# A change to a kernel

A Trainium2 kernel in raw Bass. Each change is traced through the code before it is run; then its result is given, and at the end why.

## The inputs

From the reference program:

~~~python
D_MODEL = 1024
BATCH = 1
SEQ = 256
DEPTH = 1
N_META = 16
CONV_DIM = 512
CONV_WIDTH = 31
N_HEADS = 8
QK_NOPE_DIM = 64
QK_ROPE_DIM = 32
QK_HEAD_DIM = QK_NOPE_DIM + QK_ROPE_DIM
V_HEAD_DIM = 64
Q_LORA_RANK = 256
KV_LORA_RANK = 128
ROPE_THETA = 10000.0
Q_BLOCK = 128
N_BRANCHES = 2
N_EXPERTS = 32
TOP_K = 4
D_FF = 1024
SWIGLU_LIMIT = 7.0
SWIGLU_ALPHA = 1.702
MOE_BLOCK = 256
NORM_EPS = 1e-6
NEG_INF = -1e30
COLS_CONV = 2 * CONV_DIM
COLS_Q = Q_LORA_RANK
COLS_KV = KV_LORA_RANK + QK_ROPE_DIM
COLS_GATE = N_BRANCHES * D_MODEL
IN_COLS = COLS_CONV + COLS_Q + COLS_KV + COLS_GATE
SPLITS = (COLS_CONV, COLS_CONV + COLS_Q, COLS_CONV + COLS_Q + COLS_KV)
kernel_name = 'hybrid_meta_conv_mla_moe_layer'
_drawn_inputs = setup_inputs
def setup_inputs(seed: int = 0) -> dict:
    key = jax.random.key(seed)
    ks = jax.random.split(key, 32)
    f32 = jnp.float32
    def w(k, shape, fan_in):
        return jax.random.normal(k, shape, f32) * (fan_in ** -0.5)
    def gain(k, shape):
        return 1.0 + 0.02 * jax.random.normal(k, shape, f32)
    def bias(k, shape, s=0.02):
        return s * jax.random.normal(k, shape, f32)
    Dp = DEPTH
    return {
        'x': jax.random.normal(ks[0], (BATCH, SEQ, D_MODEL), f32),
        'meta_tokens': jax.random.normal(ks[1], (N_META, D_MODEL), f32),
        'attn_norm_w': gain(ks[2], (Dp, D_MODEL)),
        'w_in': w(ks[3], (Dp, D_MODEL, IN_COLS), D_MODEL),
        'conv_dw_w': w(ks[4], (Dp, CONV_WIDTH, CONV_DIM), CONV_WIDTH),
        'conv_dw_b': bias(ks[5], (Dp, CONV_DIM)),
        'conv_ln_w': gain(ks[6], (Dp, CONV_DIM)),
        'conv_ln_b': bias(ks[7], (Dp, CONV_DIM)),
        'conv_pw2_w': w(ks[8], (Dp, CONV_DIM, D_MODEL), CONV_DIM),
        'q_a_norm_w': gain(ks[9], (Dp, Q_LORA_RANK)),
        'w_q_b': w(ks[10], (Dp, Q_LORA_RANK, N_HEADS * QK_HEAD_DIM), Q_LORA_RANK),
        'kv_a_norm_w': gain(ks[11], (Dp, KV_LORA_RANK)),
        'w_kv_b': w(ks[12], (Dp, KV_LORA_RANK, N_HEADS * (QK_NOPE_DIM + V_HEAD_DIM)), KV_LORA_RANK),
        'q_norm_w': gain(ks[13], (Dp, QK_HEAD_DIM)),
        'k_norm_w': gain(ks[14], (Dp, QK_HEAD_DIM)),
        'w_o_mla': w(ks[15], (Dp, N_HEADS * V_HEAD_DIM, D_MODEL), N_HEADS * V_HEAD_DIM),
        'gate_b': bias(ks[16], (Dp, COLS_GATE)),
        'w_out': w(ks[17], (Dp, D_MODEL, D_MODEL), D_MODEL),
        'ffn_norm_w': gain(ks[18], (Dp, D_MODEL)),
        'router_w': w(ks[19], (Dp, D_MODEL, N_EXPERTS), D_MODEL),
        'router_b': bias(ks[20], (Dp, N_EXPERTS), 0.01),
        'w_gate_up': w(ks[21], (Dp, N_EXPERTS, D_MODEL, 2 * D_FF), D_MODEL),
        'b_gate_up': bias(ks[22], (Dp, N_EXPERTS, 2 * D_FF)),
        'w_down': w(ks[23], (Dp, N_EXPERTS, D_FF, D_MODEL), D_FF),
        'b_down': bias(ks[24], (Dp, N_EXPERTS, D_MODEL)),
    }
def setup_inputs(seed=0):
    import zlib
    import numpy as np
    out = dict(_drawn_inputs(seed))
    spreads = {}
    factors = {'kv_a_norm_w': 3.008,
     'q_norm_w': 4.393,
     'k_norm_w': 3.296,
     'gate_b': 3.162,
     'b_gate_up': 5.309,
     'b_down': 6.093}
    for name, (base, spread) in spreads.items():
        noise = np.random.default_rng([zlib.crc32(name.encode()), seed]).standard_normal(out[name].shape)
        drawn = base * np.exp(spread * noise) if base else spread * noise
        out[name] = __import__('jax').numpy.asarray(drawn.astype(out[name].dtype))
    for name, factor in factors.items():
        out[name] = (out[name] * factor).astype(out[name].dtype)
    return out
~~~

## The kernel

This version passes the check below. Parts that the changes do not touch are left out, as marked.

~~~python
from contextlib import ExitStack
import numpy as np
import concourse.bass as bass
from concourse import mybir
F32 = mybir.dt.float32
BF16 = mybir.dt.bfloat16
I32 = mybir.dt.int32
U32 = mybir.dt.uint32
ALU = mybir.AluOpType
ACT = mybir.ActivationFunctionType
AX_X = mybir.AxisListType.X
P = 128
D = 1024
KD = D // P
SEQ = 256
META = 16
L = SEQ + META
# ... lines 18 to 21 left out
H = 8
# ... lines 23 to 29 left out
E = 32
TOPK = 4
FF = 1024
SLOTS = 64
EXTRA = SEQ * TOPK // SLOTS
LIMIT, ALPHA = 7.0, 1.702
EPS = 1e-6
# ... lines 37 to 43 stand in the diff
    c[:, C_ONE:C_ONE + P] = 1.0
# ... lines 45 to 49 left out
    for col, first in [(C_RK, 0), (C_RK + 32, 128), (C_RK + 64, 256), (C_RQ, META), (C_RQ + 32, META + 128)]:
# ... lines 51 to 54 left out
def bank_plan():
    plan, turns = {}, [[] for _ in range(8)]
    def add(job, bank, release, value):
        plan[job] = (bank, len(turns[bank]), (release, value))
        turns[bank].append(job)
# ... lines 60 to 70 left out
    for i, (job, release, value) in enumerate(order):
        add(job, (6 + i) % 8, release, value)
    for s in range(2 * H):
        add(("gate", s), 2 + s % 2, "gT_ready", s + 1)
        add(("s", s), 4 + s % 2, "max_ready", s + 1)
        add(("pt", s), 6 + s % 2, "probT_ready", s + 1)
# ... lines 77 to 98 stand in the diff
    ctx = ExitStack()
    with ctx:
# ... lines 101 to 104 left out
        GU, DN, W = 16384, 8192, 12248
        arena = ctx.enter_context(nc.sbuf_tensor("arena", [P, 2 * GU + DN + W], F32))
        psum = ctx.enter_context(nc.psum_tensor("psum", [P, 8, 512], F32))
        def words(at, n):
            return arena[:, at:at + n]
        def grid(at, x, y):
            return words(at, x * y).rearrange("p (x y) -> p x y", x=x)
        A0, B0, D0, W0 = 0, GU, 2 * GU, 2 * GU + DN
        gu = [[words((A0, B0)[i] + 2048 * k, 2048) for k in range(KD)] for i in range(2)]
        dn = [grid(D0 + 2048 * i, 2, 1024) for i in range(4)]
        RING = 6
        win = [grid(A0 + 2048 * s, KD, 256) for s in range(RING)]
        at = A0 + 2048 * RING
        hnT = grid(at, KD, L); at += KD * L
# ... lines 119 to 128 left out
        gT = grid(B0, 16, SEQ)
        mixT = grid(B0 + 4096, KD, SEQ)
        hc = grid(B0 + 6144, CT, PAD + L)
        sqc = grid(B0 + 6144, CT, SEQ)
        half_mix = grid(B0 + 6144, 2, SEQ)
        rsb = words(B0 + 7296, L)
# ... lines 135 to 142 stand in the diff
        v = grid(at, 3, H * VD); at += 3 * H * VD
        wqb = grid(at, 2, H * HD); at += 2 * H * HD
        wkvb = words(at, H * 128)
        rows = grid(B0 + 8192, 2, P)
        wout = grid(B0 + 8192, KD, D)
        const = words(W0, C_END)
        at = W0 + C_END
        par = words(at, R_END); at += R_END
        dw = words(at, TAPS * CT); at += TAPS * CT
# ... lines 152 to 158 stand in the diff
        sig = grid(at, 2, L); at += 2 * L
        tmp = words(at, 2304)
# ... lines 161 to 180 stand in the diff
        a_s = words(at, 512); at += 512
        y_s = words(at, 512); at += 512
# ... lines 183 to 186 left out
        ident, ones = const[:, C_ID:C_ID + P], const[:, C_ONE:C_ONE + P]
        tri, iota = const[:, C_TRI:C_TRI + P], const[:, C_IOTA:C_IOTA + 256]
        def cols(i, n):
            return small[:, i:i + n]
# ... lines 191 to 197 stand in the diff
        rankp, gate, maskt = (cols(i, 64).rearrange("p (t e) -> p t e", t=2) for i in (128, 192, 256))
        ovf = cols(320, 16)
# ... lines 200 to 202 left out
        in_const, in_rows, in_cols = sem("in_const"), sem("in_rows"), sem("in_cols")
        in_x = [sem(f"in_x{t}") for t in range(3)]
        in_win = [sem(f"in_win{s}") for s in range(RING)]
        in_wqb, in_wkvb, in_wo, in_pw2 = sem("in_wqb"), sem("in_wkvb"), sem("in_wo"), sem("in_pw2")
        in_wout, in_res, in_router, in_bias = sem("in_wout"), sem("in_res"), sem("in_router"), sem("in_bias")
        in_gu = [[sem(f"in_gu{i}_{k}") for k in range(KD)] for i in range(2)]
        in_dn = [sem(f"in_dn{i}") for i in range(4)]
        for name in ("cols_clear pads_clear hcpad_clear bias_clear par_ready xss_ready xvar_ready xroot_ready xs_ready hn_ready "
                     "squares kpe_ready lvar_ready lroot_ready lat_ready csig_ready convin_ready v_ready "
# ... lines 212 to 220 stand in the diff
        S = type("Semaphores", (), named)
# ... lines 222 to 224 left out
        piece_at = {name: (i % RING, 32 * (i // RING + 1)) for i, name in enumerate(pieces)}
# ... lines 226 to 233 left out
        def _(sp):
# ... lines 235 to 239 left out
            def load_win(i):
                slot, name = i % RING, pieces[i]
# ... lines 242 to 252 left out
                for to, frm, n in parts:
                    sp.dma_start(win[slot][:, :, to:to + n], src[:, :, frm:frm + n]).then_inc(in_win[slot], 16)
# ... lines 255 to 261 stand in the diff
                         ).then_inc(in_rows, 16)
            for i in range(1, 4):
                load_win(i)
            sp.wait_ge(S.par_ready, 1)
            sp.dma_start(wkvb, a["w_kv_b"][0]).then_inc(in_wkvb, 16)
            sp.dma_start(wqb, a["w_q_b"][0].rearrange("(k p) c -> p k c", p=P)).then_inc(in_wqb, 16)
            for i in range(4, 10):
# ... lines 269 to 274 stand in the diff
                if isinstance(e, int):
# ... lines 276 to 278 left out
                sp.dma_start(gu[i][k], src).then_inc(in_gu[i][k], 16)
            def load_dn(e, i):
                src = weights_dn[e:e + 1] if isinstance(e, int) else weights_dn[bass.ds(e, 1)]
                src = src[:, 2 * i * P:(2 * i + 2) * P, :].rearrange("a (k p) c -> p (a k) c", p=P)
                sp.dma_start(dn[i], src).then_inc(in_dn[i], 16)
            for k in range(2, 6):
# ... lines 285 to 296 stand in the diff
            for i in range(4):
                load_dn(0, i)
# ... lines 299 to 305 stand in the diff
                for k in range(KD):
                    sp.wait_ge(S.gu_done, 8 * (n - 2) + (k + 1))
                    load_gu(n, u, k)
            def next_dn(n):
                for i in range(4):
                    sp.wait_ge(S.dn_done, 4 * (n - 1) + (i + 1))
# ... lines 312 to 333 left out
            for i in range(4):
                sp.wait_ge(S.fin_act if i < 2 else S.fin_dve, i % 2 + 1)
                sp.dma_start(out[0, (i // 2) * P:(i // 2 + 1) * P, (i % 2) * 512:(i % 2 + 1) * 512], ysb[:, i, :]
                             ).then_inc(S.stored, 16)
            sp.wait_ge(S.stored, 64)
        @block.gpsimd
        def _(pool):
            nc.gpsimd.memset(small, 1.0).then_inc(S.cols_clear, 1)
            pool.wait_ge(S.cols_clear, 1)
            with nc.allow_non_contiguous_dma(reason="one value a partition"):
# ... lines 344 to 366 stand in the diff
            def fill(job):
                bank, turn, _ = plan[job]
                if turn:
                    release, value = plan[turns[bank][turn - 1]][2]
                    pe.wait_ge(named[release], value)
# ... lines 372 to 378 stand in the diff
            filled("par", nc.tensor.transpose(b[:, 128:128 + TAPS * CT], rows[0:TAPS * CT, 1, :],
                                              ident[0:TAPS * CT, 0:TAPS * CT]))
            for t in range(3):
                pe.wait_ge(S.xs_ready, t + 1)
                r = TR[t]
                for c in range(2 if t < 2 else 1):
                    b = fill(("hn", t, c))
                    for k in range(4 if t < 2 else 8):
                        kt = 4 * c + k
# ... lines 388 to 391 left out
            def project(b, piece, c0, m, n0, n):
                slot, value = piece_at[piece]
# ... lines 394 to 450 left out
            for t in range(2):
                for c in range(2):
# ... lines 453 to 456 left out
                    filled(("qt", t, c), last)
            def scores(s):
# ... lines 459 to 464 stand in the diff
            def values(s):
                h, t = s // 2, s % 2
                if s % 4 == 0:
                    fill(("ot", s // 4))
                b = psum[64 * (h % 2):64 * (h % 2) + VD, plan[("ot", s // 4)][0], t * P:(t + 1) * P]
                pe.wait_ge(S.probT_ready, s + 1)
                tiles = key_tiles(t)
                for i, (c0, n) in enumerate(tiles):
                    last = mm(b, v[0:n, c0 // P, h * VD:(h + 1) * VD], probT[0:n, s % 2, i * P:(i + 1) * P],
                              start=(i == 0), stop=(i == len(tiles) - 1))
                if s % 4 == 3:
                    filled(("ot", s // 4), last)
# ... lines 477 to 491 stand in the diff
                    last = nc.tensor.transpose(b[0:n, i * P:(i + 1) * P], prob[:, s % 2, c0:c0 + n], ident)
                filled(("pt", s), last)
# ... lines 494 to 510 left out
            pe.wait_ge(S.oT_ready, 4)
            for j in range(4):
                if j == 2:
                    pe.wait_ge(S.lnsq_ready, 1)
                    b = fill("lnvar")[:, 0:SEQ]
                    for c in range(CT):
# ... lines 517 to 556 stand in the diff
            filled("rank", mm(b[:, E:2 * E], ones, maskt[:, 0, :], start=False, stop=True))
# ... lines 558 to 588 stand in the diff
                if not isinstance(n, int) or n:
# ... lines 590 to 595 left out
                last.then_inc(S.gathered, 1)
# ... lines 597 to 623 left out
            def down(n, loads):
                pe.wait_ge(S.aT_ready, n + 1)
                for i in range(4):
# ... lines 627 to 632 left out
                    last.then_inc(S.dn_done, 1)
            def scatter(n, i):
                pe.wait_ge(S.y_ready, n + 1)
                for t in range(2):
                    for c in range(2):
                        last = mm(total(t, c), sT[i][:, 2 * c + t, :], y_s, start=False, stop=False,
                                  skip_group_check=True)
# ... lines 640 to 645 stand in the diff
                    scatter(n - 1, 1 - i)
                if not final:
# ... lines 648 to 655 stand in the diff
                item(2 * it + 2, 0, 16 * it + 32, 32 * it + 48)
            item(E - 1, 1, 16 * (E // 2), 16 * E, final=True)
            scatter(E - 1, 1)
            pe.wait_ge(S.overflow_ready, 1)
# ... lines 660 to 670 left out
        def _(act):
            f = nc.scalar.activation
            def full(job):
                bank, turn, _ = plan[job]
                act.wait_ge(bank_full[bank], turn + 1)
                return psum[:, bank, :]
# ... lines 677 to 722 left out
            f(hs, hs, ACT.Sqrt).then_inc(S.khroot_ready, 1)
            for t in range(2):
                for c in range(2):
                    nc.scalar.copy(q[:, t, c * 384:(c + 1) * 384], full(("qb", t, c))[:, 0:384]
                                   ).then_inc(S.qraw_ready, 1)
# ... lines 728 to 734 stand in the diff
                    n = 4 if t < 2 else 8
                    b = full(("kt", t, c))[0:HD, 0:n * r].rearrange("p (h j) -> p h j", h=n)
                    f(kT[0:HD, 4 * c:4 * c + n, t * P:t * P + r], b, ACT.Copy, scale=knc[0:HD, :]
                      ).then_inc(S.kT_ready, 1)
            act.wait_ge(S.qhvar_ready, 1)
# ... lines 740 to 752 stand in the diff
                n = span(t) // P
                nc.scalar.copy(probT[:, t, 0:n * P], b[:, 0:n * P])
# ... lines 755 to 757 left out
            act.wait_ge(S.gT_ready, 2 * H)
            f(gT[:, 8:16, :], gT[:, 8:16, :], ACT.Sigmoid).then_inc(S.gates_ready, 1)
            act.wait_ge(S.lncent_ready, 1)
            f(sqc, acc, ACT.Square).then_inc(S.lnsq_ready, 1)
            f(gT[:, 0:8, :], gT[:, 0:8, :], ACT.Sigmoid).then_inc(S.gates_ready, 1)
            act.wait_ge(S.lnvar_ready, 1)
            f(rsb2, rsb2, ACT.Sqrt).then_inc(S.lnroot_ready, 1)
            act.wait_ge(S.lny_ready, 1)
            for j in range(CT):
                last = f(acc[:, j, :], acc[:, j, :], ACT.Silu, bias=par[:, R_LNB + j:R_LNB + j + 1],
                         scale=par[:, R_LNW + j:R_LNW + j + 1])
            last.then_inc(S.silu_ready, 1)
# ... lines 770 to 786 stand in the diff
                nc.scalar.copy(xe[i], X.rearrange("p (k s) -> p k s", k=KD)).then_inc(S.xe_ready, 1)
            def turned_out(n, i):
                act.wait_ge(S.turned, n + 1)
                nc.scalar.copy(sT[i], X.rearrange("p (j s) -> p j s", j=4)).then_inc(S.sT_ready, 1)
# ... lines 791 to 793 left out
            def act_out(n):
                act.wait_ge(S.aT_done, n + 1)
                nc.scalar.copy(aT, Y.rearrange("p (c s) -> p c s", c=4)).then_inc(S.aT_ready, 1)
# ... lines 797 to 828 left out
        def _(dve):
            chain = [0]
            tt, ts, stt = nc.vector.tensor_tensor, nc.vector.tensor_scalar, nc.vector.scalar_tensor_tensor
            def link(ins):
                chain[0] += 1
                ins.then_inc(dve_step, 1)
                dve.wait_ge(dve_step, chain[0])
            def full(job):
                bank, turn, _ = plan[job]
                dve.wait_ge(bank_full[bank], turn + 1)
                return psum[:, bank, :]
# ... lines 840 to 854 left out
            def conv_in(j):
                b = full(("ca", j))
                dve.wait_ge(S.csig_ready, j + 1)
                tt(hc[:, j, PAD:], b[:, 0:L], sig[:, j % 2, :], ALU.mult).then_inc(S.convin_ready, 1)
            taps = [(j, k) for j in range(CT) for k in range(TAPS)]
            tap = iter(taps)
            def conv_taps(n):
                for _ in range(n):
# ... lines 863 to 866 left out
                    if k == 0:
                        ins = ts(acc[:, j, :], hc[:, j, 0:SEQ], w, par[:, R_DWB + j:R_DWB + j + 1], ALU.mult, ALU.add)
                    else:
                        ins = stt(acc[:, j, :], hc[:, j, k:k + SEQ], w, acc[:, j, :], ALU.mult, ALU.add)
# ... lines 871 to 877 left out
            ts(rsb2, full("ssq")[:, 0:SEQ], 1.0 / QL, EPS, ALU.mult, ALU.add).then_inc(S.lvar_ready, 1)
            dve.wait_ge(S.lroot_ready, 1)
            link(nc.vector.reciprocal(rsb, rsb))
            stt(ckvn, ckvn, par[:, R_KVA:R_KVA + 1], rsb, ALU.mult, ALU.mult).then_inc(S.lat_ready, 1)
            dve.wait_ge(S.lroot_ready, 2)
            link(nc.vector.reciprocal(rsb2, rsb2))
            for j in range(2):
                last = stt(qnT[:, j, :], qnT[:, j, :], par[:, R_QA + j:R_QA + j + 1], rsb2, ALU.mult, ALU.mult)
            last.then_inc(S.lat_ready, 1)
# ... lines 887 to 893 stand in the diff
                weighted = tmp[:, 0:n * ROPE]
# ... lines 895 to 910 left out
            def head_variance(ss, sq, ready):
                link(nc.vector.tensor_reduce(ss, sq.rearrange("p (g d) -> p g d", d=HD), AX_X, ALU.add))
                ts(ss, ss, 1.0 / HD, EPS, ALU.mult, ALU.add).then_inc(ready, 1)
# ... lines 914 to 917 left out
            dve.wait_ge(S.khroot_ready, 1)
# ... lines 919 to 927 stand in the diff
                    ts(qT[0:HD, 4 * c:4 * c + 4, t * P:(t + 1) * P],
                       full(("qt", t, c))[0:HD, :].rearrange("p (h j) -> p h j", h=4), qnc[0:HD, :], None,
                       ALU.mult).then_inc(S.qT_ready, 1)
# ... lines 931 to 934 left out
            for s in range(2 * H):
                h, t = s // 2, s % 2
                b = full(("s", s))
                first = C_MASK + (P if t == 0 else 0)
# ... lines 939 to 963 left out
            tt(acc, acc, rsb2.unsqueeze(1).to_broadcast([P, CT, SEQ]), ALU.mult).then_inc(S.lny_ready, 1)
            attention_mix(2)
            attention_mix(3)
            dve.wait_ge(S.ymix_ready, 4)
            dve.wait_ge(S.gates_ready, 2)
            for j in range(4):
                b = full(("yc", j)).rearrange("p (i n) -> p i n", i=2)
                if j:
                    dve.wait_ge(S.mix_ready, j)
# ... lines 973 to 998 stand in the diff
            e4 = tk[:, 0:8].rearrange("p (t e) -> p t e", t=2)
# ... lines 1000 to 1037 stand in the diff
                col = slice(e, e + 1) if isinstance(e, int) else bass.ds(e, 1)
                for t in range(2):
# ... lines 1040 to 1042 left out
                nc.vector.tensor_copy(pick[i], ident[:, col].to_broadcast([P, SLOTS])).then_inc(S.built, 1)
            def activations(n):
                dve.wait_ge(S.gu_done, 8 * n + 8)
                ts(g_s, G, LIMIT, None, ALU.min).then_inc(S.g_ready, 1)
                ts(a_s, U, LIMIT, -LIMIT, ALU.min, ALU.max).then_inc(S.a_step, 1)
                dve.wait_ge(S.g_ready, n + 1)
                dve.wait_ge(S.a_step, 2 * n + 1)
                stt(a_s, a_s, 1.0, g_s, ALU.add, ALU.mult).then_inc(S.a_step, 1)
# ... lines 1051 to 1060 stand in the diff
            dve.wait_ge(S.cnt_ready, 1)
# ... lines 1062 to 1111 left out
~~~

## The check

Each version is built for the chip and then run in the instruction-level simulator with its race detector on. The run must end, and the outputs must be finite and agree with the reference within bounds. A version can fail by a data race, a semaphore race, a deadlock, NaN or inf, wrong values, a read of memory that it has not written, or a refusal by the build. The simulator fills memory that was never written with NaN and refuses most reads of bytes that still belong to an earlier tile. The race detector takes semaphore waits and drains, with what follows from them, as order. Queue order serves between TensorE's matmuls and transposes, except in the row-tile case below; on another engine it does not order a compute instruction's write after an earlier compute instruction's read, whatever the distance. It also counts as data races, when nothing orders them, two engines on one PSUM bank and 32-partition quadrant, reads included; two matmuls from different row tiles of one tiling mode into one bank and quadrant; and two Pool instructions in which different Q7 cores both read or both write the same 16 partitions, the cores being counted from each operand's start partition. A wait on an engine's compute instruction covers its earlier compute instructions. Most reads of SBUF or PSUM bytes last written under another tensor's name are refused, padding included.

## Change 1, to the kernel above

~~~diff
--- before.py
+++ after.py
@@ -37,7 +37,7 @@
 NEG = -1e30
 SCALE = float(HD) ** -0.5
 C_ID, C_ONE, C_TRI, C_MASK, C_IOTA, C_RK, C_RQ, C_END = 0, 128, 256, 384, 656, 912, 1008, 1072
-R_ATTN, R_DWB, R_LNW, R_LNB, R_QA, R_KVA, R_GB, R_END = 0, 8, 12, 16, 20, 22, 23, 39
+R_ATTN, R_DWB, R_LNW, R_LNB, R_QA, R_KVA, R_GB, R_FFN, R_END = 0, 8, 12, 16, 20, 22, 23, 39, 47
 def constants():
     c = np.zeros((P, C_END), np.float32)
     c[:, C_ID:C_ID + P] = np.eye(P)
@@ -77,22 +77,23 @@
         if s % 4 == 0:
             add(("ot", s // 4), s // 4 % 2, "oT_ready", s // 4 + 1)
     add("lnmu", 6, "lncent_ready", 1)
+    for j in range(2):
+        add(("ym", j), 4 + j, "ymix_ready", j + 1)
     add("lnvar", 7, "lnvar_ready", 1)
+    for j in range(2, 4):
+        add(("ym", j), [6, 4][j - 2], "ymix_ready", j + 1)
     for j in range(4):
-        add(("ym", j), 2 + j, "ymix_ready", j + 1)
-    for j in range(4):
-        add(("yc", j), [0, 1, 6, 7][j], "mix_ready", j + 1)
+        add(("yc", j), [5, 7, 6, 4][j], "mix_ready", j + 1)
     for t in range(2):
         for c in range(2):
-            add(("ho", t, c), 4 + 2 * t + c, "h1_ready", 2 * t + c + 1)
+            add(("ho", t, c), 2 * t + c, "h1_ready", 2 * t + c + 1)
     for t in range(2):
         for c in range(2):
-            add(("xt", t, c), 2 * t + c, "xnT_ready", 2 * t + c + 1)
-    add("lgt", 4, "lgT_ready", 1)
-    add("lg", 5, "logits_ready", 1)
+            add(("ht", t, c), [5, 7, 6, 4][2 * t + c], "hT_ready", 2 * t + c + 1)
+        add(("lg", t), [5, 7][t], "logits_ready", t + 1)
     add("rank", 6, "rank_ready", 1)
-    add("cnt", 7, "cnt_ready", 1)
-    add("gt", 4, "gateT_ready", 1)
+    add("cnt", 4, "cnt_ready", 1)
+    add("gt", 5, "gateT_ready", 1)
     return plan, turns
 def layer(nc, a, out):
     plan, turns = bank_plan()
@@ -135,8 +136,8 @@
         rsb2 = words(B0 + 7296 + L, SEQ)
         h1 = grid(B0, 2, D)
         xn = grid(B0 + 2048, 2, D)
-        xnT = grid(B0 + 4096, KD, SEQ)
-        rest = grid(B0 + 6144, 2, D)
+        rest = words(B0 + 6144, D)
+        hT = [grid(B0 + 7168, KD, P), grid(B0 + 4096, KD, P)]
         at = B0 + 8192
         q = grid(at, 2, H * HD); at += 2 * H * HD
         kk = grid(at, 3, H * HD); at += 3 * H * HD
@@ -152,7 +153,7 @@
         small = words(at, 384); at += 384
         WB = at
         acc = grid(at, CT, SEQ); at += CT * SEQ
-        xres = grid(at, 2, D)
+        xres = [words(at, D), words(W0 + W - D, D)]
         qT = grid(at, H, SEQ); at += H * SEQ
         kT = grid(at, H, L); at += H * L
         oT = grid(at, 4, SEQ); at += 4 * SEQ
@@ -161,20 +162,21 @@
         prob = grid(at, 2, L)
         probT = grid(at + 2 * L, 2, 384)
         sm = grid(at + 2 * L + 768, 2, L); at += 2304
-        assert at <= W0 + W
+        assert at <= W0 + W - D
         at = WB
         xn3 = words(at, 3072).bitcast(BF16).rearrange("p (t s d) -> p t s d", t=2, s=3); at += 3072
         biasgu = words(at, 2 * FF); at += 2 * FF
         wp = [grid(at + 384 * i, 2, 192) for i in range(2)]; at += 768
         ph = [words(at + 64 * i, 64).bitcast(BF16).rearrange("p (t s) -> p t s", t=2) for i in range(2)]; at += 128
         pick = [words(at + 64 * i, 64) for i in range(2)]; at += 128
-        bdown = words(at, D)
-        xe = [grid(at + 512 * i, KD, SLOTS) for i in range(2)]; at += 1024
-        sT = [grid(at + 512 * i, 4, P) for i in range(2)]; at += 1024
+        xe = [grid(at + 1024 * i, KD, SLOTS) for i in range(2)]
+        sT = [grid(at + 1024 * i + 512, 4, P) for i in range(2)]
+        bdown = words(at + 1024, D); at += 2048
         fnw = words(at, D)
         rwt = grid(at + D, KD, E)
-        lgT = words(at + D + 256, SEQ)
         tk = words(at + D + 512, 512)
+        router_bias = tk[:, 384:384 + E]
+        gateT = tk[:, 128:384]
         g_s = words(at, 512); at += 512
         sg = words(at, 512)
         aT = grid(at, 4, P); at += 512
@@ -191,7 +193,7 @@
         ssx, rsx, knc, qnc, knr, qnr, hs = cols(0, 3), cols(3, 3), cols(6, 1), cols(7, 1), cols(8, 32), cols(40, 32), \
             cols(72, 24)
         mx, nmx, psm, prs = cols(96, 2), cols(98, 2), cols(100, 2), cols(102, 2)
-        rbc, ssh, rsh, ovn = cols(104, 1), cols(105, 2), cols(107, 2), cols(109, 1)
+        ssh, rsh, ovn = cols(105, 2), cols(107, 2), cols(109, 1)
         ovni = cols(110, 1).bitcast(I32)
         hsq, warm = cols(111, 16), cols(127, 1)
         qscale, qnscale = cols(320, 16), cols(336, 16)
@@ -212,9 +214,9 @@
                      "kraw_ready qraw_ready ksq_ready qsq_ready khvar_ready khroot_ready qhvar_ready qhroot_ready k_ready q_ready "
                      "kT_ready qT_ready max_ready exp_ready prob_ready probT_ready gT_ready gates_ready oT_ready conv_ready "
                      "lncent_ready lnsq_ready lnvar_ready lnroot_ready lny_ready silu_ready ymix_ready mix_ready "
-                     "h1_ready h1ss_ready h1var_ready h1root_ready xn_ready xnT_ready hi_ready rest_ready "
-                     "mid_ready split_ready lgT_ready logits_ready top_ready exp4_ready mask_ready rank_ready "
-                     "cnt_ready gate_ready gateT_ready front_done overflow_ready gu_done dn_done built gathered "
+                     "h1_ready h1ss_ready h1var_ready h1root_ready xn_ready hT_ready hi_ready rest_ready pick_clear "
+                     "mid_ready split_ready router_ready vals_ready logits_ready top_ready exp4_ready mask_ready rank_ready "
+                     "cnt_ready gate_ready gateT_ready overflow_ready gu_done dn_done built gathered "
                      "xe_ready turned sT_ready g_ready a_step sg_ready act_ready aT_done aT_ready y_ready scattered "
                      "fin_act fin_dve stored").split():
             sem(name)
@@ -255,7 +257,7 @@
             load_win(0)
             for src, row, n in [("attn_norm_w", R_ATTN, 8), ("conv_dw_b", R_DWB, 4), ("conv_ln_w", R_LNW, 4),
                                 ("conv_ln_b", R_LNB, 4), ("q_a_norm_w", R_QA, 2), ("kv_a_norm_w", R_KVA, 1),
-                                ("gate_b", R_GB, 16)]:
+                                ("gate_b", R_GB, 16), ("ffn_norm_w", R_FFN, 8)]:
                 sp.dma_start(rows[row:row + n, 0, :], a[src][0].rearrange("(r c) -> r c", c=P)
                             ).then_inc(in_rows, 16)
             sp.dma_start(rows[0:TAPS * CT, 1, :], a["conv_dw_w"][0].rearrange("j (c p) -> (j c) p", p=P)
@@ -269,6 +271,7 @@
                 load_win(i)
             sp.dma_start(wo, a["w_o_mla"][0].rearrange("(k p) c -> p k c", p=P)).then_inc(in_wo, 16)
             sp.dma_start(pw2, a["conv_pw2_w"][0].rearrange("(k p) c -> p k c", p=P)).then_inc(in_pw2, 16)
+            sp.dma_start(xres[1], x[P:2 * P, :]).then_inc(in_res, 16)
             for i in range(10, len(pieces)):
                 load_win(i)
             def load_gu(e, i, k):
@@ -285,12 +288,12 @@
                 sp.wait_ge(*piece_used["g", k])
                 load_gu(0, 0, k)
             sp.wait_ge(S.oT_ready, 4)
+            sp.dma_start(xres[0], x[0:P, :]).then_inc(in_res, 16)
             sp.dma_start(wout, a["w_out"][0].rearrange("(k p) c -> p k c", p=P)).then_inc(in_wout, 16)
-            for t in range(2):
-                sp.dma_start(xres[:, t, :], x[t * P:(t + 1) * P, :]).then_inc(in_res, 16)
             sp.dma_start(fnw, a["ffn_norm_w"][0].partition_broadcast(P)
                          ).then_inc(in_router, 16)
             sp.dma_start(rwt, a["router_w"][0].rearrange("(k p) e -> p k e", p=P)).then_inc(in_router, 16)
+            sp.dma_start(router_bias, a["router_b"][0].partition_broadcast(P)).then_inc(in_router, 16)
             for k in (0, 1, 6, 7):
                 load_gu(0, 0, k)
             sp.wait_ge(S.mix_ready, 4)
@@ -299,7 +302,8 @@
             sp.wait_ge(S.h1_ready, 4)
             for k in range(4, 8):
                 load_gu(1, 1, k)
-            sp.wait_ge(S.front_done, 1)
+            sp.wait_ge(S.split_ready, 2)
+            sp.wait_ge(S.logits_ready, 2)
             for k in range(4):
                 load_gu(1, 1, k)
             def next_gu(n, u):
@@ -344,23 +348,20 @@
                 for to, src in [(knc, "k_norm_w"), (qnc, "q_norm_w")]:
                     pool.dma_start(to[0:NOPE, :], a[src][0, 0:NOPE].rearrange("(p a) -> p a", a=1)
                                    ).then_inc(in_cols, 16)
-                pool.dma_start(rbc[0:E, :], a["router_b"][0].rearrange("(p a) -> p a", a=1)).then_inc(in_cols, 16)
             for to, src in [(knr, "k_norm_w"), (qnr, "q_norm_w")]:
                 pool.dma_start(to, a[src][0, NOPE:HD].partition_broadcast(P)
                                ).then_inc(in_cols, 16)
             nc.gpsimd.memset(hc[:, :, 0:PAD], 0.0).then_inc(S.pads_clear, 1)
             pool.wait_ge(S.par_ready, 1)
             nc.gpsimd.memset(kk[:, 2, :], 0.0).then_inc(S.pads_clear, 1)
-            pool.wait_ge(S.h1_ready, 4)
-            pool.dma_start(bdown[0:E, :], a["b_down"][0]).then_inc(in_bias, 16)
-            for t in range(2):
-                pool.wait_ge(S.xn_ready, t + 1)
-                nc.gpsimd.tensor_copy(xn3[:, t, 0, :], xn[:, t, :]).then_inc(S.hi_ready, 1)
-            for t in range(2):
-                pool.wait_ge(S.rest_ready, t + 1)
-                nc.gpsimd.tensor_copy(xn3[:, t, 1, :], rest[:, t, :]).then_inc(S.mid_ready, 1)
+            pool.wait_ge(S.oT_ready, 4)
+            nc.gpsimd.memset(biasgu, 0.0).then_inc(S.bias_clear, 1)
             pool.wait_ge(S.bias_clear, 1)
             pool.dma_start(biasgu[0:E, :], a["b_gate_up"][0]).then_inc(in_bias, 16)
+            pool.wait_ge(S.ymix_ready, 4)
+            for i in range(2):
+                nc.gpsimd.memset(wp[i], 0.0).then_inc(S.pick_clear, 1)
+            pool.dma_start(bdown[0:E, :], a["b_down"][0]).then_inc(in_bias, 16)
         @block.tensor
         def _(pe):
             mm = nc.tensor.matmul
@@ -372,7 +373,7 @@
                 return psum[:, bank, :]
             def filled(job, ins):
                 ins.then_inc(bank_full[plan[job][0]], 1)
-            pe.wait_ge(in_rows, 16 * 8)
+            pe.wait_ge(in_rows, 16 * 9)
             pe.wait_ge(in_const, 16)
             b = fill("par")
             nc.tensor.transpose(b[:, 0:R_END], rows[0:R_END, 0, :], ident[0:R_END, 0:R_END])
@@ -459,6 +460,21 @@
                 h, t = s // 2, s % 2
                 filled(("s", s), mm(fill(("s", s))[:, 0:span(t)], qT[0:HD, h, t * P:(t + 1) * P],
                                     kT[0:HD, h, 0:span(t)], start=True, stop=True))
+            def gate_tile(s, first, last):
+                b = fill(("gate", s)) if first == 0 else psum[:, plan["gate", s][0], :]
+                slot, value = piece_at["g", s // 2]
+                pe.wait_ge(in_win[slot], value)
+                for k in range(first, last):
+                    ins = mm(b[:, 0:SEQ], win[slot][:, k, P * (s % 2):P * (s % 2) + P], hnT[:, k, META:META + SEQ],
+                             start=(k == 0), stop=(k == KD - 1))
+                if last == KD:
+                    filled(("gate", s), ins)
+            def residual(t):
+                pe.wait_ge(in_res, 32 - 16 * t)
+                for c in range(2):
+                    mm(fill(("ho", t, c)), ident, xres[t][:, c * 512:(c + 1) * 512], start=True, stop=False,
+                       skip_group_check=True)
+            gate_tile(0, 0, KD)
             pe.wait_ge(S.kT_ready, 5)
             pe.wait_ge(S.qT_ready, 4)
             scores(0)
@@ -477,15 +493,14 @@
             def key_tiles(t):
                 return [(c0, min(P, span(t) - c0)) for c0 in range(0, span(t), P)]
             for s in range(2 * H):
-                b = fill(("gate", s))[:, 0:SEQ]
-                slot, value = piece_at["g", s // 2]
-                pe.wait_ge(in_win[slot], value)
-                for k in range(KD):
-                    if k == 2 and s:
-                        values(s - 1)
-                    last = mm(b, win[slot][:, k, P * (s % 2):P * (s % 2) + P], hnT[:, k, META:META + SEQ],
-                              start=(k == 0), stop=(k == KD - 1))
-                filled(("gate", s), last)
+                if s + 1 < 2 * H:
+                    gate_tile(s + 1, 0, 2)
+                if s:
+                    values(s - 1)
+                if s + 1 < 2 * H:
+                    gate_tile(s + 1, 2, KD)
+                else:
+                    residual(1)
                 pe.wait_ge(S.prob_ready, s + 1)
                 b = fill(("pt", s))
                 for i, (c0, n) in enumerate(key_tiles(s % 2)):
@@ -517,40 +532,47 @@
                         last = mm(b, ones, sqc[:, c, :], start=(c == 0), stop=(c == CT - 1))
                     filled("lnvar", last)
                 mixer(("ym", j), wo, oT)
+            residual(0)
             pe.wait_ge(in_pw2, 16)
             pe.wait_ge(S.silu_ready, 1)
             for j in range(4):
                 mixer(("yc", j), pw2, acc)
             pe.wait_ge(in_wout, 16)
-            held = {(t, c): fill(("ho", t, c)) for t in range(2) for c in range(2)}
-            for k in range(KD):
-                pe.wait_ge(S.mix_ready, k // 2 + 1)
-                for t in range(2):
+            def total(t, c):
+                return psum[:, 2 * t + c, :]
+            def project_out(t, first, last):
+                for k in range(first, last):
+                    pe.wait_ge(S.mix_ready, k // 2 + 1)
                     for c in range(2):
-                        last = mm(held[t, c], mixT[:, k, t * P:(t + 1) * P], wout[:, k, c * 512:(c + 1) * 512],
-                                  start=(k == 0), stop=(k == KD - 1))
+                        ins = mm(total(t, c), mixT[:, k, t * P:(t + 1) * P], wout[:, k, c * 512:(c + 1) * 512],
+                                 start=False, stop=False, skip_group_check=True)
                         if k == KD - 1:
-                            filled(("ho", t, c), last)
-            for t in range(2):
-                pe.wait_ge(S.xn_ready, t + 1)
+                            filled(("ho", t, c), ins)
+            def turn_state(t):
                 for c in range(2):
-                    b = fill(("xt", t, c))
+                    pe.wait_ge(S.h1_ready, 2 * t + c + 1)
+                    b = fill(("ht", t, c))
                     for k in range(4):
                         kt = 4 * c + k
-                        last = nc.tensor.transpose(b[:, k * P:(k + 1) * P], xn[:, t, kt * P:(kt + 1) * P], ident)
-                    filled(("xt", t, c), last)
-            pe.wait_ge(in_router, 32)
-            pe.wait_ge(S.xnT_ready, 4)
-            b = fill("lgt")[0:E, 0:SEQ]
-            for k in range(KD):
-                last = mm(b, rwt[:, k, :], xnT[:, k, :], start=(k == 0), stop=(k == KD - 1))
-            filled("lgt", last)
-            pe.wait_ge(S.lgT_ready, 1)
-            b = fill("lg")
-            for t in range(2):
-                last = nc.tensor.transpose(b[:, t * E:(t + 1) * E], lgT[0:E, t * P:(t + 1) * P], ident[0:E, 0:E])
-            filled("lg", last)
-            pe.wait_ge(S.mask_ready, 1)
+                        last = nc.tensor.transpose(b[:, k * P:(k + 1) * P], h1[:, t, kt * P:(kt + 1) * P], ident)
+                    filled(("ht", t, c), last)
+            def router(t):
+                pe.wait_ge(S.router_ready, 1)
+                b = fill(("lg", t))[:, 0:E]
+                for k in range(KD):
+                    if k % 4 == 0:
+                        pe.wait_ge(S.hT_ready, 2 * t + k // 4 + 1)
+                    last = mm(b, hT[t][:, k, :], rwt[:, k, :], start=(k == 0), stop=(k == KD - 1))
+                filled(("lg", t), last)
+            project_out(0, 0, KD)
+            project_out(1, 0, 2)
+            turn_state(0)
+            project_out(1, 2, 4)
+            router(0)
+            project_out(1, 4, KD)
+            turn_state(1)
+            router(1)
+            pe.wait_ge(S.mask_ready, 2)
             b = fill("rank")
             mm(b[:, 0:E], tri, maskt[:, 0, :], start=True, stop=True)
             mm(b[:, E:2 * E], tri, maskt[:, 1, :], start=True, stop=False)
@@ -558,31 +580,23 @@
             b = fill("cnt")
             mm(b[:, 0:E], ones, maskt[:, 0, :], start=True, stop=False)
             filled("cnt", mm(b[:, 0:E], ones, maskt[:, 1, :], start=False, stop=True))
-            pe.wait_ge(S.gate_ready, 1)
+            pe.wait_ge(S.gate_ready, 2)
             b = fill("gt")
             for t in range(2):
                 last = nc.tensor.transpose(b[0:E, t * P:(t + 1) * P], gate[:, t, :], ident)
             filled("gt", last)
-            def total(t, c):
-                return psum[:, 2 * t + c, :]
-            for bank in range(4):
+            def free(bank):
                 release, value = plan[turns[bank][-1]][2]
                 pe.wait_ge(named[release], value)
-            for t in range(2):
-                for c in range(2):
-                    mm(total(t, c), ident, h1[:, t, c * 512:(c + 1) * 512], start=True, stop=False,
-                       skip_group_check=True)
-            pe.wait_ge(S.gateT_ready, 1)
-            pe.wait_ge(in_bias, 32)
-            pe.wait_ge(S.split_ready, 2)
-            for t in range(2):
-                for c in range(2):
-                    last = mm(total(t, c), lgT[0:E, t * P:(t + 1) * P], bdown[0:E, c * 512:(c + 1) * 512],
-                              start=False, stop=False, skip_group_check=True)
-            last.then_inc(S.front_done, 1)
-            for bank in range(4, 8):
-                release, value = plan[turns[bank][-1]][2]
-                pe.wait_ge(named[release], value)
+            def down_biases():
+                pe.wait_ge(S.gateT_ready, 1)
+                pe.wait_ge(in_bias, 32)
+                for bank in range(4):
+                    free(bank)
+                for t in range(2):
+                    for c in range(2):
+                        mm(total(t, c), gateT[0:E, t * P:(t + 1) * P], bdown[0:E, c * 512:(c + 1) * 512],
+                           start=False, stop=False, skip_group_check=True)
             G, U, X, Y = (psum[:, bank, :] for bank in range(4, 8))
             def gather(n, i):
                 pe.wait_ge(S.built, n + 1)
@@ -640,6 +654,8 @@
                 last.then_inc(S.scattered, 1)
             def item(n, i, gu_loads, dn_loads, first=False, final=False):
                 gate_up(n, i, gu_loads)
+                if first:
+                    down_biases()
                 if not final:
                     gather(n + 1, 1 - i)
                 if not first:
@@ -648,8 +664,13 @@
                     turn(n + 1, 1 - i)
                 turn_act(n)
                 down(n, dn_loads)
+            free(6)
+            pe.wait_ge(S.split_ready, 2)
             gather(0, 0)
             turn(0, 0)
+            for bank in (4, 5, 7):
+                free(bank)
+            pe.wait_ge(in_bias, 32)
             item(0, 0, 16, 16, first=True)
             with pe.Fori(0, E // 2 - 1) as it:
                 item(2 * it + 1, 1, 16 * it + 16, 32 * it + 32)
@@ -728,7 +749,7 @@
             act.wait_ge(S.qraw_ready, 4)
             f(head_sq[1], q.rearrange("p t c -> p (t c)"), ACT.Square).then_inc(S.qsq_ready, 1)
             conv_gate(3)
-            act.wait_ge(in_cols, 80)
+            act.wait_ge(in_cols, 64)
             for t in range(3):
                 r = TR[t]
                 for c in range(2 if t < 2 else 1):
@@ -740,13 +761,17 @@
             f(hsq, hsq, ACT.Sqrt).then_inc(S.qhroot_ready, 1)
             def heads_out(j):
                 nc.scalar.copy(oT[:, j, :], full(("ot", j))[:, 0:SEQ]).then_inc(S.oT_ready, 1)
+            def gate_out(s):
+                f(gT[:, s, :], full(("gate", s))[:, 0:SEQ], ACT.Identity, bias=par[:, R_GB + s:R_GB + s + 1]
+                  ).then_inc(S.gT_ready, 1)
+            gate_out(0)
             for s in range(2 * H):
                 h, t = s // 2, s % 2
                 act.wait_ge(S.max_ready, s + 1)
                 f(prob[:, t, 0:span(t)], sm[:, t, 0:span(t)], ACT.Exp, bias=nmx[:, t:t + 1],
                   scale=qscale[:, t * H + h:t * H + h + 1], accum_out=psm[:, t:t + 1]).then_inc(S.exp_ready, 1)
-                f(gT[:, s, :], full(("gate", s))[:, 0:SEQ], ACT.Identity, bias=par[:, R_GB + s:R_GB + s + 1]
-                  ).then_inc(S.gT_ready, 1)
+                if s + 1 < 2 * H:
+                    gate_out(s + 1)
                 if s and s % 4 == 0:
                     heads_out(s // 4 - 1)
                 b = full(("pt", s))
@@ -770,17 +795,19 @@
             for t in range(2):
                 act.wait_ge(S.h1_ready, 2 * t + 2)
                 f(xn[:, t, :], h1[:, t, :], ACT.Square, accum_out=ssh[:, t:t + 1]).then_inc(S.h1ss_ready, 1)
-            act.wait_ge(S.h1var_ready, 1)
-            f(rsh, ssh, ACT.Sqrt).then_inc(S.h1root_ready, 1)
-            for t in range(2):
+                act.wait_ge(S.h1var_ready, t + 1)
+                f(rsh[:, t:t + 1], ssh[:, t:t + 1], ACT.Sqrt).then_inc(S.h1root_ready, 1)
                 for c in range(2):
-                    nc.scalar.copy(xnT[:, 4 * c:4 * c + 4, t * P:(t + 1) * P],
-                                   full(("xt", t, c)).rearrange("p (k n) -> p k n", k=4)).then_inc(S.xnT_ready, 1)
-            f(lgT[0:E, :], full("lgt")[0:E, 0:SEQ], ACT.Identity, bias=rbc[0:E, :]).then_inc(S.lgT_ready, 1)
-            act.wait_ge(S.top_ready, 1)
-            e4 = tk[:, 0:8]
-            f(e4, e4, ACT.Exp).then_inc(S.exp4_ready, 1)
-            nc.scalar.copy(lgT[0:E, :], full("gt")[0:E, 0:SEQ]).then_inc(S.gateT_ready, 1)
+                    nc.scalar.copy(hT[t][:, 4 * c:4 * c + 4, :],
+                                   full(("ht", t, c)).rearrange("p (k n) -> p k n", k=4)).then_inc(S.hT_ready, 1)
+                act.wait_ge(S.xn_ready, t + 1)
+                nc.scalar.copy(xn3[:, t, 0, :], xn[:, t, :]).then_inc(S.hi_ready, 1)
+                act.wait_ge(S.rest_ready, t + 1)
+                nc.scalar.copy(xn3[:, t, 1, :], rest).then_inc(S.mid_ready, 1)
+                act.wait_ge(S.top_ready, t + 1)
+                e4 = tk[:, 4 * t:4 * t + 4]
+                f(e4, e4, ACT.Exp).then_inc(S.exp4_ready, 1)
+            nc.scalar.copy(gateT[0:E, :], full("gt")[0:E, 0:SEQ]).then_inc(S.gateT_ready, 1)
             X, Y = psum[:, 6, :], psum[:, 7, :]
             def rows_out(n, i):
                 act.wait_ge(S.gathered, n + 1)
@@ -887,7 +914,7 @@
             conv_in(1)
             conv_taps(24)
             conv_in(2)
-            dve.wait_ge(in_cols, 80)
+            dve.wait_ge(in_cols, 64)
             def rotary(y, tiles, nr, rope, sq_ready):
                 n, half = tiles * H, ROPE // 2
                 heads = y.rearrange("p t (h d) -> p (t h) d", d=HD)
@@ -919,9 +946,9 @@
             link(nc.vector.reciprocal(hs, hs))
             k_heads = kk.rearrange("p t (h d) -> p (t h) d", d=HD)
             tt(k_heads, k_heads, hs.unsqueeze(2).to_broadcast([P, 3 * H, HD]), ALU.mult).then_inc(S.k_ready, 1)
-            conv_in(3)
             dve.wait_ge(S.qraw_ready, 4)
             rotary(q, 2, qnr, C_RQ, S.qsq_ready).then_inc(S.q_ready, 1)
+            conv_in(3)
             head_variance(hsq, head_sq[1], S.qhvar_ready)
             for t in range(2):
                 for c in range(2):
@@ -973,26 +1000,10 @@
                 link(tt(half_mix, b, gT[:, 2 * j:2 * j + 2, :], ALU.mult))
                 tt(mixT[:, 2 * j:2 * j + 2, :], mixT[:, 2 * j:2 * j + 2, :], half_mix, ALU.add
                    ).then_inc(S.mix_ready, 1)
-            dve.wait_ge(in_res, 32)
-            for t in range(2):
-                for c in range(2):
-                    tt(h1[:, t, c * 512:(c + 1) * 512], full(("ho", t, c)), xres[:, t, c * 512:(c + 1) * 512],
-                       ALU.add).then_inc(S.h1_ready, 1)
-            dve.wait_ge(S.h1ss_ready, 2)
-            ts(ssh, ssh, 1.0 / D, EPS, ALU.mult, ALU.add).then_inc(S.h1var_ready, 1)
-            dve.wait_ge(S.h1root_ready, 1)
-            link(nc.vector.reciprocal(rsh, rsh))
-            dve.wait_ge(in_router, 32)
-            for t in range(2):
-                stt(xn[:, t, :], h1[:, t, :], rsh[:, t:t + 1], fnw, ALU.mult, ALU.mult).then_inc(S.xn_ready, 1)
-            nc.vector.memset(biasgu, 0.0).then_inc(S.bias_clear, 1)
-            nc.vector.memset(wp[0], 0.0)
-            nc.vector.memset(wp[1], 0.0)
-            for t in range(2):
-                dve.wait_ge(S.hi_ready, t + 1)
-                tt(rest[:, t, :], xn[:, t, :], xn3[:, t, 0, :], ALU.subtract).then_inc(S.rest_ready, 1)
+            dve.wait_ge(in_router, 48)
+            tt(rwt, rwt, par[:, R_FFN:R_FFN + KD].unsqueeze(2).to_broadcast([P, KD, E]), ALU.mult
+               ).then_inc(S.router_ready, 1)
             logits = tk[:, 8:72].rearrange("p (t e) -> p t e", t=2)
-            link(nc.vector.tensor_copy(logits, full("lg")[:, 0:2 * E].rearrange("p (t e) -> p t e", t=2)))
             v8 = tk[:, 72:88].rearrange("p (t e) -> p t e", t=2)
             i8 = tk[:, 88:104].bitcast(U32).rearrange("p (t e) -> p t e", t=2)
             f8 = tk[:, 104:120].rearrange("p (t e) -> p t e", t=2)
@@ -1000,38 +1011,44 @@
             sum4, inv4 = tk[:, 120:122], tk[:, 122:124]
             hot = tk[:, 128:384].rearrange("p (t k e) -> p t k e", t=2, k=TOPK)
             for t in range(2):
-                last = nc.vector.max(v8[:, t, :], logits[:, t, :])
-            last.then_inc(S.logits_ready, 1)
-            dve.wait_ge(S.logits_ready, 1)
-            tt(e4, v8[:, :, 0:TOPK], v8[:, :, 0:1].to_broadcast([P, 2, TOPK]), ALU.subtract).then_inc(S.top_ready, 1)
-            for t in range(2):
+                for c in range(2):
+                    nc.vector.tensor_copy(h1[:, t, c * 512:(c + 1) * 512], full(("ho", t, c))
+                                          ).then_inc(S.h1_ready, 1)
+                dve.wait_ge(S.h1ss_ready, t + 1)
+                ts(ssh[:, t:t + 1], ssh[:, t:t + 1], 1.0 / D, EPS, ALU.mult, ALU.add).then_inc(S.h1var_ready, 1)
+                dve.wait_ge(S.h1root_ready, t + 1)
+                link(nc.vector.reciprocal(rsh[:, t:t + 1], rsh[:, t:t + 1]))
+                stt(xn[:, t, :], h1[:, t, :], rsh[:, t:t + 1], fnw, ALU.mult, ALU.mult).then_inc(S.xn_ready, 1)
+                dve.wait_ge(S.hi_ready, t + 1)
+                tt(rest, xn[:, t, :], xn3[:, t, 0, :], ALU.subtract).then_inc(S.rest_ready, 1)
+                link(stt(logits[:, t, :], full(("lg", t))[:, 0:E], rsh[:, t:t + 1], router_bias, ALU.mult, ALU.add))
+                nc.vector.max(v8[:, t, :], logits[:, t, :]).then_inc(S.logits_ready, 1)
+                dve.wait_ge(S.logits_ready, t + 1)
+                tt(e4[:, t, :], v8[:, t, 0:TOPK], v8[:, t, 0:1].to_broadcast([P, TOPK]), ALU.subtract
+                   ).then_inc(S.top_ready, 1)
                 link(nc.vector.max_index(i8[:, t, :], v8[:, t, :], logits[:, t, :]))
-            link(nc.vector.tensor_copy(f8, i8))
-            for t in range(2):
-                last = tt(hot[:, t], iota[:, 0:E].unsqueeze(1).to_broadcast([P, TOPK, E]),
-                          f8[:, t, 0:TOPK].unsqueeze(2).to_broadcast([P, TOPK, E]), ALU.is_equal)
-            link(last)
-            for t in range(2):
-                last = nc.vector.tensor_reduce(maskt[:, t, :], hot[:, t].rearrange("p k e -> p e k"), AX_X, ALU.add)
-            last.then_inc(S.mask_ready, 1)
-            dve.wait_ge(S.exp4_ready, 1)
-            link(nc.vector.tensor_reduce(sum4, e4, AX_X, ALU.add))
-            link(nc.vector.reciprocal(inv4, sum4))
-            link(tt(e4, e4, inv4.unsqueeze(2).to_broadcast([P, 2, TOPK]), ALU.mult))
-            for t in range(2):
-                last = tt(hot[:, t], hot[:, t], e4[:, t, :].unsqueeze(2).to_broadcast([P, TOPK, E]), ALU.mult)
-            link(last)
-            for t in range(2):
-                last = nc.vector.tensor_reduce(gate[:, t, :], hot[:, t].rearrange("p k e -> p e k"), AX_X, ALU.add)
-            last.then_inc(S.gate_ready, 1)
-            dve.wait_ge(S.mask_ready, 1)
+                link(nc.vector.tensor_copy(f8[:, t, :], i8[:, t, :]))
+                link(tt(hot[:, t], iota[:, 0:E].unsqueeze(1).to_broadcast([P, TOPK, E]),
+                        f8[:, t, 0:TOPK].unsqueeze(2).to_broadcast([P, TOPK, E]), ALU.is_equal))
+                nc.vector.tensor_reduce(maskt[:, t, :], hot[:, t].rearrange("p k e -> p e k"), AX_X, ALU.add
+                                        ).then_inc(S.mask_ready, 1)
+                dve.wait_ge(S.mid_ready, t + 1)
+                tt(xn3[:, t, 2, :], rest, xn3[:, t, 1, :], ALU.subtract).then_inc(S.split_ready, 1)
+                dve.wait_ge(S.exp4_ready, t + 1)
+                link(nc.vector.tensor_reduce(sum4[:, t:t + 1], e4[:, t, :], AX_X, ALU.add))
+                link(nc.vector.reciprocal(inv4[:, t:t + 1], sum4[:, t:t + 1]))
+                link(ts(e4[:, t, :], e4[:, t, :], inv4[:, t:t + 1], None, ALU.mult))
+                dve.wait_ge(S.mask_ready, t + 1)
+                link(tt(hot[:, t], hot[:, t], e4[:, t, :].unsqueeze(2).to_broadcast([P, TOPK, E]), ALU.mult))
+                nc.vector.tensor_reduce(gate[:, t, :], hot[:, t].rearrange("p k e -> p e k"), AX_X, ALU.add
+                                        ).then_inc(S.gate_ready, 1)
             link(stt(rankp, full("rank")[:, 0:2 * E].rearrange("p (t e) -> p t e", t=2), 1.0, maskt, ALU.add,
                      ALU.mult))
             ts(rankp, rankp, -1.0, None, ALU.add).then_inc(S.rank_ready, 1)
             counts = ov_s[:, 0:E]
             nc.vector.tensor_copy(counts, full("cnt")[:, 0:E]).then_inc(S.cnt_ready, 1)
             dve.wait_ge(S.rank_ready, 1)
-            dve.wait_ge(S.gate_ready, 1)
+            dve.wait_ge(S.gate_ready, 2)
             G, U = psum[:, 4, :], psum[:, 5, :]
             def build(e, i, base):
                 numbers = iota[:, 0:SLOTS] if isinstance(base, int) else iota[:, bass.ds(base, SLOTS)]
@@ -1051,10 +1068,8 @@
                 dve.wait_ge(S.a_step, 2 * n + 2)
                 dve.wait_ge(S.sg_ready, n + 1)
                 tt(a_s, a_s, sg, ALU.mult).then_inc(S.act_ready, 1)
+            dve.wait_ge(S.pick_clear, 2)
             build(0, 0, 0)
-            for t in range(2):
-                dve.wait_ge(S.mid_ready, t + 1)
-                tt(xn3[:, t, 2, :], rest[:, t, :], xn3[:, t, 1, :], ALU.subtract).then_inc(S.split_ready, 1)
             build(1, 1, 0)
             valid, place = ov_s[:, 32:128], ov_s[:, 128:224]
             code = ov_s[:, 224:320]
~~~

### Trace

1. Hunks in order.
- Constants: `R_FFN` at 23+16 = 39, `R_END` 47; `par` grows 8 words.
- Plan: `ym`, `yc`, `ho` banks move; `ht`, `lg` become per half; `xt`, `lgt` go.
- Layout: `rest` is one 1024-word buffer, `hT` replaces `xnT`; `xres[1]` moves to the end of W; `bdown` now shares `xe[1]`/`sT[1]`; `router_bias` and `gateT` lie in `tk`.
- Semaphores: `hT_ready`, `pick_clear`, `router_ready` added, `front_done` gone; `vals_ready` never used.
- SP: ninth `in_rows` DMA, early `xres[1]`, `router_bias`, new wait before `load_gu(1, 1, 0..3)`.
- Pool: memsets in, bf16 copies out.
- PE: gate tiles one step ahead, residual through PSUM, per-half router, `down_biases` in item 0.
- ACT and DVE: `gate_out` one ahead, per-half tail; `conv_in(3)` moved.

2. Counts. `in_rows`: eight rows DMAs plus the taps = 9, matching `16 * 9`. `in_cols`: knc, qnc, knr, qnr = 64, both waits 64. `in_router`: fnw, rwt, bias = 48. `in_bias`: biasgu and bdown = 32. The par transpose needs 47 columns, and the taps start at 128. The copy into `par` is left out; R_FFN is good if it runs to `R_END`.

3. Space. WB = 1072+47+124+384 = 1627 into W. Attention phase: acc 1024, qT 2048, kT 2176, oT 1024, sig 544, tmp 2304 = 9120, ending at 10747, under 12248-1024 = 11224; the assert holds. MoE phase from WB: xn3 0-3072, biasgu 3072-5120, wp 5120-5888, ph to 6016, pick to 6144, xe[0] to 6656, sT[0] to 7168, xe[1]/sT[1]/bdown 7168-8192, fnw 8192-9216, rwt to 9472, tk 9728-10240; y_s ends at 10240. W ends at 10621, leaving 381 words (1524 bytes) for `ov_s`, where 389 stood before. Its size line is left out; printed uses reach column 320, which fits.

4. Does `router_bias` hit a live `xres[1]`? `xres[1]` is WB+9597 to 10621; `router_bias` is 10112-10144, inside it. Its reader `residual(1)` runs at s = 15, before `pt(15)` and `values(15)`. The router DMA follows `sp.wait_ge(S.oT_ready, 4)`, whose fourth increment needs `values(15)`, later in PE order, and matmuls complete in order. So the read is over. No earlier printed buffer reaches 9597 for the early load to overwrite.

5. `in_res`: residual(1) waits 16, residual(0) waits 32. The second DMA is issued only after oT_ready 4, hence after the 16 wait passed. Only `xres[1]` can meet that 16. `xres[0]` takes qT words 1024-2048, whose score reads are done by oT_ready 4.

6. Gate loop, can PE and ACT lock? PE before the loop fills gate 0; ACT drains it before the loop. s = 0: PE does gate 1 (bank 3), then waits prob_ready 1; ACT does exp 0, gate_out(1). s = 4: PE gate 5 waits gT_ready 4, drained by ACT in trip 2; `values(3)` completes ot 0; gate 5 finishes. ACT trip 4: exp, gate_out(5), heads_out(0), all reachable. s = 15: residual(1) waits gT_ready 15 and 16, and gate_out(15) belongs to ACT trip 14, which needs gate 15, filled in PE trip 14. No cycle. Where the next `scores` is called is left out and unchanged.

7. `conv_in(3)` now stands behind qraw_ready 4 and `rotary(q, ...)`. Does that starve a bank? `conv_gate(3)`, giving csig_ready 4, already stood on ACT after its own qraw_ready 4 wait and the qsq Square. The old conv_in(3) therefore needed both conditions as well; no new dependency closes a loop.

8. Banks after attention. Bank 4: s14, ym0, ym3, yc3, ht(1,1), cnt. Bank 5: s15, ym1, yc0, ht(0,0), lg0, gt. Bank 6: pt14, lnmu, ym2, yc2, ht(1,0), rank. Bank 7: pt15, lnvar, yc1, ht(0,1), lg1. Banks 0-3: ot2, ot3, gate14, gate15, then ho. PE fills in these orders. ym3 waits ymix_ready 1, from ym0, filled earlier; yc0 waits ymix_ready 2; yc1 waits lnvar_ready. Each release comes from a consumer whose input PE has already issued.

9. Accumulation in banks 0-3: the identity matmul starts with `start=True`, later ones with `start=False`. The Trainium skill's PSUM page says VectorE accesses leave the has_written bits alone, so DVE's copy into h1 does not spoil the sum. The next PE write there is `down_biases`, after `free(bank)` on h1_ready 1-4: no bank collision. The total stays h1 plus experts, as the removed identity seeding made it.

10. Tail, t = 0. DVE copies ho(0,*), h1_ready 1, 2. ACT Square gives h1ss 1; DVE h1var 1; ACT root; DVE reciprocal linked, xn_ready 1, waits hi_ready 1. ACT meanwhile takes both ht banks, which PE fills after h1_ready 1, 2 and mix_ready; then hi. DVE rest, then lg0: PE router(0) needs hT_ready 1, 2 and router_ready 1, all given. ACT mid, then top_ready 1 from DVE, exp4. DVE mask, split, gate. t = 1 repeats with banks 6, 4 and 7. No circular wait.

11. Is `rest` rewritten at t = 1 while read? ACT's read is covered by mid_ready 1. DVE's own read for split is not linked itself, but the later `link(tensor_reduce(sum4...))` waits on a later DVE instruction and covers it. `hot` is multiplied after mask_ready t+1. `gateT` covers `hot`; ACT writes it only after gt is full, behind gate_ready 2.

12. Overlays in B. hT[1] covers mixT's first half; ACT writes it after turn_state(1), which follows all project_out. hT[0] (B0+7168) covers rsb/rsb2, whose readers precede mix_ready. `load_gu(1, 1, 0..3)` waits split_ready 2 and logits_ready 2: router(1), turn_state, both xn reads and both rest reads lie before those. wout is freed by h1_ready 4.

13. Pool. biasgu memset covers kT after oT_ready 4, score reads over. wp covers oT after ymix_ready 4, all ym matmuls over; DVE waits pick_clear 2 before build. Memsets start at partition 0 and are disjoint. bdown goes into the prob/probT area, whose PE reads are over; the body of attention_mix is left out.

14. bdown against xe[1]: ACT writes xe[1] after gather(1, 1), issued on PE after `down_biases`. y_s over gateT is written after down(0), also later. gather(0, 0) reads hi and mid, covered by split_ready 2, since DVE waited mid_ready. xn3 over acc and xres[0]: PE read those before ho filled.

15. Router values: (h1·(w·R))·r + b equals the old formula up to rounding; the par layout `(r c)` matches rwt's `(k p)`. DVE scales rwt in place before router_ready. A top-4 flip needs a near tie.

16. Weighing: no fault was found. The riskiest new access is `router_bias` over `xres[1]`, closed by `sp.wait_ge(S.oT_ready, 4)`; behind it come the unseen `ov_s` size and the early bdown load. The forecast is a pass.

Verdict before the run: it passes the check (chance of passing: 82 in 100).

### Result

The version passed the check.

## Why change 1 passed

A near version failed with a data race:

~~~text
RaceCondition: Single-core race (core 0)
WRITE(arena) without proper synchronization with prior op WRITE(arena) that updates in_bias to 32, but this WRITE only waited on in_bias >= 0. The prior op is SDMA packets on SWDGE queue 0 (qPoolDynamic) engines 0,1,2,3,4,5,6,7,8,9,10,11,12,13,14,15 (#5 on engine 0).
Prior Instruction I-715 :  PL DMACopy out=[dt.float32@arena_set+48731:[[53208, 32], [1, 1024]]] in=[dt.float32@in_b_down_set:[[1024, 32], [1, 1024]]] queue=qPoolDynamic mode=Copy oob_is_err=True cce_op=AluOpType.bypass single_packet=False ant_dge_precooked=False  update:S[in_bias]+=16
[cut]
~~~

From that version to this one:

~~~diff
--- before.py
+++ after.py
@@ -170,7 +170,7 @@
         ph = [words(at + 64 * i, 64).bitcast(BF16).rearrange("p (t s) -> p t s", t=2) for i in range(2)]; at += 128
         pick = [words(at + 64 * i, 64) for i in range(2)]; at += 128
-        bdown = words(at, D)
-        xe = [grid(at + 512 * i, KD, SLOTS) for i in range(2)]; at += 1024
-        sT = [grid(at + 512 * i, 4, P) for i in range(2)]; at += 1024
+        xe = [grid(at + 1024 * i, KD, SLOTS) for i in range(2)]
+        sT = [grid(at + 1024 * i + 512, 4, P) for i in range(2)]
+        bdown = words(at + 1024, D); at += 2048
         fnw = words(at, D)
         rwt = grid(at + D, KD, E)
@@ -655,4 +655,6 @@
             def item(n, i, gu_loads, dn_loads, first=False, final=False):
                 gate_up(n, i, gu_loads)
+                if first:
+                    down_biases()
                 if not final:
                     gather(n + 1, 1 - i)
@@ -661,6 +663,4 @@
                 if not final:
                     turn(n + 1, 1 - i)
-                if first:
-                    down_biases()
                 turn_act(n)
                 down(n, dn_loads)
~~~

`bdown` shares its words with the buffers that ACT fills from the gathered rows, and its DMA reports only through `in_bias`. Here `bdown = words(at + 1024, D)` covers `xe[1]` and `sT[1]`. Their first writer follows `gather(1, 1)`, which PE issues after `if first:` / `down_biases()`. That function waits `pe.wait_ge(in_bias, 32)`, as PE already did before `item(0, 0, 16, 16, first=True)`. `S.gathered` reaches 2 only after that, so ACT's copy follows both the DMA's write and PE's bias reads.

In the near version `bdown = words(at, D)` covered `xe[0]` and `xe[1]`. The message's offset 48731 is W0 40960 + WB 1627 + 6144, the first word of `xe[0]`. The cut message does not name the second write. It is likely ACT's `nc.scalar.copy(xe[i], ...)` for item 0: it follows `gather(0, 0)`, which PE issues before any `in_bias` wait. Even with the DMA landed, that copy would overwrite biases not yet read, as `down_biases()` came later still (not run on a chip).

The kernel before the change had the same overlay, but its `pe.wait_ge(in_bias, 32)` and bias matmuls stood before `gather(0, 0)`.

The rule is the check's: a wait on an engine's compute instruction covers its earlier compute instructions. The Trainium skill's DMA page adds that only the full count means landed data.

The trace in hindsight. Step 14 decided it: "ACT writes xe[1] after gather(1, 1), issued on PE after `down_biases`". That closes the overwrite of unread biases. The DMA's own write needs `pe.wait_ge(in_bias, 32)` as well, which step 14 does not quote; step 2 only counts the 32. Step 16 ranked `router_bias` over `xres[1]` first, and its list does not name the overlay that broke the near version: "the early bdown load" is step 13's doubt about the earlier users of those words.

Steps 2, 3, 6 and 13 lean on left-out lines: the `par` copy, the `ov_s` size, the later `scores` calls and the body of `attention_mix`. The pass settles these doubts for the simulator.

To carry over. When a DMA's destination shares words with a working buffer and its wait moves later in the program, find the first writer of every overlaid buffer and check that its chain of waits includes the DMA's full count and the last read of the loaded data.
